# A change to a kernel

A Trainium2 kernel in Tile for eight cores. Each change is traced through the code before it is run; then its result is given, and at the end why.

## The inputs

From the reference program:

~~~python
D_MODEL = 2048
BATCH = 1
SEQ = 256
DEPTH = 2
CHUNK = 64
QB = 128
HEAD_DIM = 64
A_HEADS = 16
A_KV_HEADS = 4
WINDOW = 128
WINDOW_CHUNKS = WINDOW // CHUNK
B_HEADS = 16
KV_RANK = 256
IDX_HEADS = 8
IDX_DIM = 64
TOPK_MAX = 256
C_HEADS = 16
C_HEAD_DIM = 128
NUM_BUCKETS = 32
MAX_DISTANCE = 128
D_FF = 5632
CONV_W = 3
EPS = 1e-6
N_EVEN = (DEPTH + 1) // 2
N_ODD = DEPTH // 2
EVEN_SPLITS = (A_HEADS * HEAD_DIM, A_KV_HEADS * HEAD_DIM, A_KV_HEADS * HEAD_DIM,
               B_HEADS * HEAD_DIM, KV_RANK, IDX_HEADS * IDX_DIM, IDX_DIM, IDX_HEADS)
EVEN_IN = sum(EVEN_SPLITS)
MIX_WIDTH_EVEN = (A_HEADS + B_HEADS) * HEAD_DIM
MIX_WIDTH_ODD = C_HEADS * C_HEAD_DIM
kernel_name = 'hybrid_chunk_causal_swa_dsa_stickbreak_convffn'
_drawn_inputs = setup_float32
def setup_float32(seed: int = 0) -> dict:
    key = jax.random.key(0)
    ks = jax.random.split(key, 21)
    D = D_MODEL
    def nrm(k, shape, scale):
        return jax.random.normal(k, shape, jnp.float32) * scale
    return {
        'x': nrm(ks[0], (BATCH, SEQ, D), 1.0),
        'c': nrm(ks[1], (BATCH, D), 1.0),
        'rel_bias': nrm(ks[2], (NUM_BUCKETS, A_HEADS + B_HEADS), 0.5),
        'ada_w': nrm(ks[3], (DEPTH, D, 6 * D), D ** -0.5),
        'ada_b': nrm(ks[4], (DEPTH, 6 * D), 0.02),
        'norm_mix_g': 1.0 + nrm(ks[5], (DEPTH, D), 0.02),
        'norm_ffn_g': 1.0 + nrm(ks[6], (DEPTH, D), 0.02),
        'ev_w_in': nrm(ks[7], (N_EVEN, D, EVEN_IN), D ** -0.5),
        'ev_kv_norm_g': 1.0 + nrm(ks[8], (N_EVEN, KV_RANK), 0.02),
        'ev_w_uk': nrm(ks[9], (N_EVEN, B_HEADS, HEAD_DIM, KV_RANK), KV_RANK ** -0.5),
        'ev_w_uv': nrm(ks[10], (N_EVEN, B_HEADS, KV_RANK, HEAD_DIM), KV_RANK ** -0.5),
        'ev_sinks': nrm(ks[11], (N_EVEN, A_HEADS), 0.5),
        'ev_w_out': nrm(ks[12], (N_EVEN, MIX_WIDTH_EVEN, D), MIX_WIDTH_EVEN ** -0.5),
        'od_w_in': nrm(ks[13], (N_ODD, D, 3 * MIX_WIDTH_ODD), D ** -0.5),
        'od_w_out': nrm(ks[14], (N_ODD, MIX_WIDTH_ODD, D), MIX_WIDTH_ODD ** -0.5),
        'ffn_w_up': nrm(ks[15], (DEPTH, D, 2 * D_FF), D ** -0.5),
        'ffn_conv_w': nrm(ks[16], (DEPTH, CONV_W, 2 * D_FF), CONV_W ** -0.5),
        'ffn_conv_b': nrm(ks[17], (DEPTH, 2 * D_FF), 0.02),
        'ffn_w_down': nrm(ks[18], (DEPTH, D_FF, D), D_FF ** -0.5),
        'final_g': 1.0 + nrm(ks[19], (D,), 0.02),
    }
def setup_float32(seed=0):
    import zlib
    import numpy as np
    out = dict(_drawn_inputs(seed))
    spreads = {}
    factors = {'norm_mix_g': 3.079,
     'norm_ffn_g': 3.011,
     'ev_kv_norm_g': 8.0,
     'ev_sinks': 64.0,
     'ffn_conv_b': 3.607,
     'final_g': 8.296}
    for name, (base, spread) in spreads.items():
        noise = np.random.default_rng([zlib.crc32(name.encode()), seed]).standard_normal(out[name].shape)
        drawn = base * np.exp(spread * noise) if base else spread * noise
        out[name] = __import__('jax').numpy.asarray(drawn.astype(out[name].dtype))
    for name, factor in factors.items():
        out[name] = (out[name] * factor).astype(out[name].dtype)
    return out
def setup_inputs():
    return {k: jnp.asarray(v).astype(jnp.bfloat16) for k, v in setup_float32(0).items()}
~~~

## The kernel

This version passes the check below.

~~~python
import numpy as np
import ml_dtypes
from concourse import mybir, masks
import concourse.bass as bass
BF, F32, F16 = mybir.dt.bfloat16, mybir.dt.float32, mybir.dt.float16
AF = mybir.ActivationFunctionType
OP = mybir.AluOpType
AX = mybir.AxisListType
ET = mybir.EngineType
EPS = 1e-6
OFF = (0, 128, 320, 448, 576, 256)
NEG = -1e30
_RUNS = [(15, 165),
         (14, 27), (13, 18), (12, 14), (11, 9), (10, 7), (9, 4), (8, 4), (7, 1), (6, 1), (5, 1), (4, 1), (3, 1), (2, 1), (1, 1), (0, 1), (17, 1), (18, 1), (19, 1), (20, 1), (21, 1), (22, 1), (23, 1), (24, 4), (25, 4), (26, 7), (27, 9), (28, 14), (29, 18), (30, 27), (31, 38)]
_BUCKETS = [b for b, n in _RUNS for _ in range(n)]
def input_shard_spec():
    a = ("core_a", "core_b", "hbm")
    return {
        "x": (None, None, a),
        "norm_mix_g": (None, a), "norm_ffn_g": (None, a), "final_g": (a,),
        "ev_w_uk": (None, a, None, None), "ev_w_uv": (None, a, None, None), "ev_sinks": (None, a),
        "ev_w_out": (None, None, a), "od_w_out": (None, None, a),
        "ffn_w_down": (None, a, None),
    }
def _tables():
    k = np.arange(128)
    ident = np.eye(128)
    anti = np.eye(128)[::-1]
    nlow = -(k[:, None] >= k[None, :]).astype(np.float32)
    strict = (k[:, None] < k[None, :]).astype(np.float32)
    dmask = np.where(k[:, None] < k[None, :], 0.0, NEG)
    ones = np.ones((128, 128))
    tab = np.concatenate([ident, anti, nlow, strict, dmask, ones, -ones], axis=1)
    onehot = np.zeros((32, 384))
    onehot[np.array(_BUCKETS), np.arange(384)] = 1.0
    ch = np.arange(256) // 64
    valid = np.where(ch[None, :] <= ch[:, None], 0.0, NEG).astype(np.float32)
    sel = np.tile(np.eye(32), (4, 1))
    pick = np.zeros((4, 2, 16, 2, 2, 8))
    for h in range(4):
        for b in range(2):
            for g in range(2):
                pick[h, b, :, g, b, 4 * g + h] = 8.0 ** -1.5
    spread = np.zeros((128, 128))
    spread[:16] = np.tile(np.eye(16), (1, 8))
    sel = np.ascontiguousarray(np.concatenate([sel, pick.reshape(128, 32), spread], axis=1)).astype(np.float32)
    bf = lambda a: np.ascontiguousarray(a).astype(ml_dtypes.bfloat16)
    return bf(tab), bf(onehot), np.ascontiguousarray(valid), sel
def kernel(tc, ins, outs):
    nc = tc.nc
    V, S, T, G, SP = nc.vector, nc.scalar, nc.tensor, nc.gpsimd, nc.sync
    out = outs[0]
    assert len(_BUCKETS) == 384
    tab_np, onehot_np, valid_np, sel_np = _tables()
    tab_d, onehot_d, valid_d, sel_d = [nc.inline_tensor(a, name=n) for a, n in ((tab_np, "tab_d"), (onehot_np, "onehot_d"), (valid_np, "valid_d"), (sel_np, "sel_d"))]
    from contextlib import ExitStack
    with ExitStack() as es:
        P = es.enter_context(tc.sbuf_pool(name="p", bufs=1))
        W = es.enter_context(tc.sbuf_pool(name="w", bufs=1))
        A = es.enter_context(tc.sbuf_pool(name="a", bufs=2))
        PS = es.enter_context(tc.psum_pool(name="ps", bufs=1))
        def pt(shape, dt, name):
            return P.tile(shape, dt, name=name)
        def at(shape, dt, name, bufs=2):
            size = (4 if dt == F32 else 2) * int(np.prod(shape[1:]))
            for lim, n in ((512, 8), (1024, 8), (2048, 5)):
                if size <= lim and size > lim // 8:
                    t = A.tile([128, lim // 4], F32, name=name, tag=f"t{lim}", bufs=n)[0:shape[0]]
                    if dt != F32:
                        t = t.bitcast(dt)
                    t = t[:, 0:int(np.prod(shape[1:]))]
                    if len(shape) == 3:
                        t = t.rearrange("p (a b) -> p a b", a=shape[1])
                    return t
            return A.tile(shape, dt, name=name, tag=name, bufs=bufs)
        def ps(dt=F32, tag="mm", bufs=4, n=None):
            n = n or (512 if dt == F32 else 1024)
            return PS.tile([128, n], dt, name="ps_" + tag, tag=tag, bufs=bufs)
        def pss():
            return ps(tag="st", bufs=2)
        def psa(dt=F32):
            return ps(dt=dt, tag="at", bufs=2)
        es.enter_context(tc.manual_schedule(engines={ET.PE, ET.SP}))
        S.preload_act_table_set("natural_log_exp_and_others")
        recent = []
        ahead, split = [4], [1]
        small = []
        def one(dst, src):
            d = SP.dma_start(out=dst, in_=src)
            if len(recent) >= ahead[0]:
                tc.add_manual_dep(d.ins, recent[-ahead[0]].ins.name,
                                  mybir.DependencyInfo(mybir.DependencyClass.Sync, mybir.DependencyReason.DATA),
                                  reason="limit the loads in flight")
            recent.append(d)
            if small and len(recent) > 2:
                small.pop(0)()
        def wdma(dst, src, parts=2):
            parts = parts * split[0] if parts == 2 else parts
            n = dst.shape[1] // parts
            for i in range(parts):
                one(dst[:, n * i:n * i + n], src[:, n * i:n * i + n])
        def w4(shape, name, tag="w4"):
            return W.tile(shape, BF, name=name, tag=tag, bufs={"w4": 8, "ada": 4, "dn": 5}[tag])
        def wu(i, name):
            return W.tile([128, 8, (320, 384)[i]], BF, name=name, tag=f"wu{i}", bufs=4)
        pid = SP.partition_id()
        xin = pt([128, 2, 256], BF, "xin")
        SP.dma_start(out=xin[:], in_=ins["x"][0].rearrange("(t p) f -> p t f", p=128))
        tab = pt([128, 7, 128], BF, "tab")
        S.dma_start(out=tab[:, 0], in_=tab_d[:, 0:128])
        c16 = pt([16, 128], BF, "c16")
        S.dma_start(out=c16[:], in_=ins["c"][0].rearrange("(k p) -> k p", p=128))
        ident, anti, nlow, strict, dmask, ones, nones = [tab[:, i] for i in range(7)]
        rows = pt([18, 256], BF, "rows")
        SP.dma_start(out=rows[0:12], in_=ins["ada_b"].rearrange("l (j f) -> (l j) f", j=6)[:, bass.ds(pid * 256, 256)])
        def later(dst, src):
            def go():
                with nc.allow_non_contiguous_dma(reason="small columns"):
                    SP.dma_start(out=dst, in_=src)
            small.append(go)
        S.dma_start(out=rows[12:14], in_=ins["norm_mix_g"][:, :])
        S.dma_start(out=rows[14:16], in_=ins["norm_ffn_g"][:, :])
        S.dma_start(out=rows[16:17], in_=ins["final_g"].rearrange("(o f) -> o f", o=1))
        S.dma_start(out=rows[17:18], in_=ins["ev_kv_norm_g"][:, :])
        rb = pt([32, 4], BF, "rb")
        oneh = pt([32, 384], BF, "oneh")
        selt = pt([128, 192], F32, "selt")
        sel, pick, spread = selt[:, 0:32], selt[:, 32:64].rearrange("p (g c) -> p g c", g=2), selt[0:16, 64:192]
        valid = pt([32, 256], F32, "valid")
        sinks = pt([128, 2], BF, "sinks")
        later(rb[:, 0:2], ins["rel_bias"][:, bass.ds(pid * 2, 2)])
        later(rb[:, 2:4], ins["rel_bias"][:, bass.ds(pid * 2 + 16, 2)])
        later(sinks[:], ins["ev_sinks"][:, :].broadcast_to([128, 2]))
        later(oneh[:], onehot_d[:])
        later(tab[:, 1:7], tab_d[:, 128:896].rearrange("p (n f) -> p n f", f=128))
        later(selt[:], sel_d[:])
        for hb in range(2):
            later(valid[16 * hb:16 * hb + 16], valid_d[bass.ds(pid * 16 + hb * 128, 16), :])
        uk = pt([128, 256], BF, "uk")
        later(uk[:], ins["ev_w_uk"][0].rearrange("h d r -> (h d) r"))
        uv = pt([128, 2, 2, 64], BF, "uv")
        for t in range(2):
            later(uv[:, t], ins["ev_w_uv"][0].rearrange("h (t p) d -> p t h d", p=128)[:, t])
        cvr = pt([16, 832], BF, "cvr")
        cw_v = ins["ffn_conv_w"].rearrange("l t (g f) -> (l t g) f", g=2)
        cb_v = ins["ffn_conv_b"].rearrange("l (g f) -> (l g) f", g=2)
        later(cvr[0:12, 0:704], cw_v[:, bass.ds(pid * 704, 704)])
        later(cvr[12:16, 0:704], cb_v[:, bass.ds(pid * 704, 704)])
        ada_v = ins["ada_w"].rearrange("l (k p) (j f) -> p l k j f", p=128, j=6)
        def load_ada(l, j):
            ts = []
            for i in range(2):
                t = w4([128, 8, 256], f"ada{l}{j}{i}", "ada")
                wdma(t[:], ada_v[:, l, 8 * i:8 * i + 8, j, bass.ds(pid * 256, 256)])
                ts.append(t)
            return ts
        ada_t = {}
        for j in (1, 0):
            ada_t[0, j] = load_ada(0, j)
        win = ins["ev_w_in"][0].rearrange("(k p) f -> p k f", p=128)
        w_ix = pt([128, 2, 584], BF, "w_ix")
        wdma(w_ix[:], ins["ev_w_in"][0][bass.ds(pid * 256, 256), 2816:3400].rearrange("(k p) f -> p k f", p=128), parts=1)
        w_cl = [w4([128, 8, 256], f"w_cl{i}") for i in range(2)]
        for i in range(2):
            wdma(w_cl[i][:], win[:, 8 * i:8 * i + 8, 2560:2816])
        kvg = pid // 2
        w_kv = w4([128, 16, 128], "w_kv")
        w_qa = w4([128, 16, 128], "w_qa")
        w_qb = w4([128, 16, 128], "w_qb")
        wdma(w_qa[:], win[:, :, bass.ds(pid * 128, 128)], parts=4)
        wdma(w_kv[:, :, 0:64], win[:, :, bass.ds(kvg * 64 + 1024, 64)])
        wdma(w_kv[:, :, 64:128], win[:, :, bass.ds(kvg * 64 + 1280, 64)])
        wdma(w_qb[:], win[:, :, bass.ds(pid * 128 + 1536, 128)], parts=4)
        def load_out(name, src):
            v = src.rearrange("(k p) f -> p k f", p=128)
            ts = []
            for i in range(2):
                t = w4([128, 8, 256], f"{name}{i}")
                wdma(t[:], v[:, 8 * i:8 * i + 8])
                ts.append(t)
            return ts
        up_v = ins["ffn_w_up"].rearrange("l (k p) (g f) -> p l k g f", p=128, g=2)
        def load_up(l, ps_=(0, 1)):
            ts = {}
            for i in ps_:
                c0, cn_ = ((0, 320), (320, 384))[i]
                for g in range(2):
                    for kc in range(2):
                        n = f"up{l}{i}{g}{kc}"
                        t = wu(i, n)
                        wdma(t[:], up_v[:, l, 8 * kc:8 * kc + 8, g, bass.ds(pid * 704 + c0, cn_)], parts=4)
                        ts[i, g, kc] = t
            return ts
        def up_w(up, g, k, c0, n):
            i = 0 if c0 < 320 else 1
            c0 -= 320 * i
            return up[i, g, k // 8][:, k % 8, c0:c0 + n]
        dn5 = pt([128, 2048], BF, "dn5")
        V.memset(dn5[64:128], 0.0)
        def load_down(l):
            ts = []
            for k in range(6):
                n = 128 if k < 5 else 64
                t = w4([128, 2048], f"dn{l}{k}", "dn") if k < 5 else dn5
                wdma(t[0:n], ins["ffn_w_down"][l, OFF[k]:OFF[k] + n])
                ts.append(t)
            return ts
        ada_t[0, 2] = load_ada(0, 2)
        w_out0 = load_out("wo", ins["ev_w_out"][0])
        ada_t[0, 4] = load_ada(0, 4)
        ada_t[0, 3] = load_ada(0, 3)
        up0 = load_up(0)
        dn0 = load_down(0)
        ada_t[0, 5] = load_ada(0, 5)
        for j in (1, 0):
            ada_t[1, j] = load_ada(1, j)
        identh = pt([128, 128], F16, "identh")
        V.tensor_copy(identh[:], ident)
        identf = pt([128, 128], F32, "identf")
        V.tensor_copy(identf[:], ident)
        ones8 = pt([8, 128], F32, "ones8")
        V.memset(ones8[:], 1.0)
        onesb = pt([128, 1], BF, "onesb")
        V.memset(onesb[:], 1.0)
        ones1 = pt([128, 1], F32, "ones1")
        V.memset(ones1[:], 1.0)
        epst = pt([128, 1], F32, "epst")
        V.memset(epst[:], EPS)
        def stt(out_, in0, scalar, in1, op0, op1):
            V.scalar_tensor_tensor(out=out_, in0=in0, scalar=scalar, in1=in1, op0=op0, op1=op1)
        HM = pt([128, 8, 2, 256], F16, "HM")
        HL = pt([128, 8, 2, 256], BF, "HL")
        HF = pt([128, 8, 2, 256], F16, "HF")
        FR = HL[:].rearrange("p a b f -> p (a b f)").rearrange("p (h c R f) -> p h c R f", h=2, c=2, R=8)
        FIN = HM[:].rearrange("p a b f -> p (a b f)").bitcast(BF).rearrange("p (h c R f) -> p h c R f", h=2, c=2, R=8)
        SSQ = pt([8, 4, 128], F32, "SSQ")
        WIP = pt([16, 8, 2, 8], F32, "WIP")
        MK = pt([128, 2, 256], BF, "MK")
        FS = pt([128, 2, 8, 1], F32, "FS")
        OB = pt([128, 2, 8, 2, 128], F16, "OB")
        OBv = [OB[:, h] for h in range(2)]
        QIP = OB[0:64].rearrange("p a b c d -> p (a b c d)").bitcast(F32).rearrange("p (R h b q) -> p R h b q", R=8, h=8, b=2)
        KIP = HL[0:64].rearrange("p a b f -> p (a b f)").bitcast(F32).rearrange("p (R k) -> p R k", R=8)
        groups = [list(range(8))]
        shared = [HM[:], HL[:], HF[:], OB[:], SSQ[:], WIP[:], MK[:], FS[:]]
        cc = es.enter_context(tc.collective(replica_groups=groups, shared_outs=shared, sems=44))
        used = [0]
        def bcast(dst, src, **kw):
            sem = cc.sems[used[0]]
            used[0] += 1
            cc.remote_dma_broadcast_einops(dst, src, remote_sem=sem, **kw)
            cc.wait_inc(sem, 16, acquire=[dst])
        x = pt([128, 2, 256], F32, "x")
        pst = ps(dt=BF)
        for ft in range(2):
            for t in range(2):
                T.transpose(pst[:, ft * 256 + t * 128: ft * 256 + t * 128 + 128], xin[:, t, ft * 128:ft * 128 + 128], ident)
        V.tensor_copy(x[:].rearrange("p a b -> p (a b)"), pst[:, 0:512])
        def norm_sq(hb, full=False):
            n = 256 if full else 128
            sl = slice(128 * hb, 128 * hb + n)
            sq = at([128, 2, n], F32 if full else BF, "sq")
            for ft in range(2):
                V.tensor_tensor(out=sq[:, ft], in0=x[:, ft, sl], in1=x[:, ft, sl], op=OP.mult)
            return sq
        def norm_ssq(sq, slot, full=False):
            n = 256 if full else 128
            p = pss()
            for ft in range(2):
                T.matmul(p[0:1, 0:n], ones1[:] if full else onesb[:], sq[:, ft], start=(ft == 0), stop=(ft == 1))
            r = at([1, n], F32, "ssqrow")
            V.tensor_copy(r, p[0:1, 0:n])
            dst = SSQ[:, slot:slot + n // 128].rearrange("p a b -> p (a b)")
            bcast(dst, r, repeat="R p f -> S (R p) f")
            return dst
        def rstd_bc(src, n):
            p = pss()
            T.matmul(p[:, 0:n], ones8[:], src, start=True, stop=True)
            rs = at([128, n], F32, "rs")
            S.activation(rs, p[:, 0:n], AF.Ln, bias=epst[:], scale=1.0 / 2048)
            S.activation(rs, rs, AF.Exp, scale=-0.5)
            return rs
        src = norm_ssq(norm_sq(0, True), 0, True)
        cols = pt([128, 2, 18], F32, "cols")
        pst = ps(dt=BF)
        for ft in range(2):
            T.transpose(pst[:, ft * 32:ft * 32 + 18], rows[:, ft * 128:ft * 128 + 128], ident[0:18, 0:18])
        V.tensor_copy(cols[:], pst[:, 0:64].rearrange("p (a b) -> p a b", a=2)[:, :, 0:18])
        pst = ps()
        T.matmul(pst[0:4, 0:384], rb[:], oneh[:], start=True, stop=True)
        ubf = pt([4, 384], BF, "ubf")
        V.tensor_copy(ubf[:], pst[0:4, 0:384])
        u_d = tc.dram_tile([4, 384], BF, name="u_d")
        S.dma_start(out=u_d[:], in_=ubf[:])
        BT = pt([128, 4, 256], BF, "BT")
        ud = u_d[:]
        S.dma_start(out=BT[:], in_=bass.AP(ud.tensor, ud.offset, [[1, 128], [384, 4], [1, 256]]))
        cf = pt([16, 128], F32, "cf")
        t1 = pt([16, 128], F32, "t1")
        V.tensor_copy(cf[:], c16[:])
        V.tensor_scalar(out=t1[:], in0=cf[:], scalar1=-80.0, scalar2=None, op0=OP.max)
        S.activation(t1[:], t1[:], AF.Exp, scale=-1.0)
        S.activation(t1[:], t1[:], AF.Ln, bias=1.0)
        S.activation(t1[:], t1[:], AF.Exp, scale=-1.0)
        V.tensor_tensor(out=cf[:], in0=cf[:], in1=t1[:], op=OP.mult)
        pc = pss()
        T.matmul(pc[:, 0:16], cf[:], identf[0:16, 0:16], start=True, stop=True)
        cact = pt([128, 16, 2], F16, "cact")
        V.tensor_copy(cact[:, :, 0], pc[:, 0:16])
        V.tensor_tensor(out=cact[:, :, 1], in0=pc[:, 0:16], in1=cact[:, :, 0], op=OP.subtract)
        mods = pt([128, 12, 2], F32, "mods")
        gsc = pt([128, 4, 2], F32, "gsc")
        def mod(l, j):
            ts = ada_t[l, j]
            pm = pss()
            n = 2 if l == 0 and j < 2 else 1
            for ft in range(2):
                for k in range(16):
                    T.matmul(pm[:, n * ft:n * ft + n], ts[k // 8][:, k % 8, ft * 128:ft * 128 + 128], cact[:, k, 0:n],
                             start=(k == 0), stop=(k == 15))
            m = mods[:, l * 6 + j]
            if n == 2:
                V.tensor_reduce(out=m, in_=pm[:, 0:4].rearrange("p (a b) -> p a b", b=2), axis=AX.X, op=OP.add)
                V.tensor_tensor(out=m, in0=m, in1=cols[:, :, l * 6 + j], op=OP.add)
            else:
                V.tensor_tensor(out=m, in0=pm[:, 0:2], in1=cols[:, :, l * 6 + j], op=OP.add)
            if j in (1, 4):
                n = (12 if j == 1 else 14) + l
                stt(gsc[:, 2 * l + j // 4], m, 1.0, cols[:, :, n], OP.add, OP.mult)
        def M(l, j, ft):
            return mods[:, l * 6 + j, ft:ft + 1]
        def norm_h(src, l, which, hb, dst):
            sl = slice(128 * hb, 128 * hb + 128)
            rs = rstd_bc(src, 128)
            hf = at([128, 2, 128], F32, "hf")
            hi = at([128, 2, 128], F16, "hi")
            for ft in range(2):
                stt(hf[:, ft], x[:, ft, sl], gsc[:, 2 * l + which, ft:ft + 1], rs, OP.mult, OP.mult)
            S.activation(hi[:, 0], hf[:, 0], AF.Identity, bias=M(l, 3 * which, 0))
            V.tensor_scalar(out=hi[:, 1], in0=hf[:, 1], scalar1=M(l, 3 * which, 1), scalar2=None, op0=OP.add)
            bcast(dst[:, :, :, sl], hi, repeat="R p t f -> S p R t f")
        mod(0, 1)
        rs0 = rstd_bc(src, 256)
        mod(0, 0)
        V.memset(BT[64:128, 0:2, 192:256], NEG)
        V.memset(BT[0:64, 0:2, 0:64], NEG)
        hf0 = at([128, 2, 256], F32, "hf0")
        hi0 = at([128, 2, 256], F16, "hi0")
        lo0 = at([128, 2, 256], F16, "lo0")
        for ft in range(2):
            stt(hf0[:, ft], x[:, ft], gsc[:, 0, ft:ft + 1], rs0, OP.mult, OP.mult)
            S.activation(hi0[:, ft], hf0[:, ft], AF.Identity, bias=M(0, 0, ft))
            stt(lo0[:, ft], hf0[:, ft], M(0, 0, ft), hi0[:, ft], OP.add, OP.subtract)
        bcast(HM[:], hi0, repeat="R p t f -> S p R t f")
        qipv = HF[0:64].rearrange("p a b f -> p (a b f)").bitcast(F32).rearrange("p (b h q) -> p b h q", b=2, h=8)
        qip = [qipv[:, b] for b in range(2)]
        for pr2 in range(2):
            p = ps()
            for i in range(2):
                for n in range(4):
                    c = 128 * (2 * pr2 + i)
                    T.matmul(p[:, 256 * i:256 * i + 256], w_ix[:, n // 2, c:c + 128], (hi0, lo0)[n % 2][:, n // 2],
                             start=(n == 0), stop=(n == 3))
            for b in range(2):
                pv = p[:].rearrange("p (i b q) -> p i b q", i=2, b=2)[:, :, b]
                dv = qip[b][:, 4 * pr2:4 * pr2 + 4].rearrange("p (i o) q -> p i o q", o=2)
                S.activation(dv[:, :, 0], pv[0:64], AF.Copy)
                V.tensor_copy(dv[:, :, 1], pv[64:128])
        p = ps()
        for n in range(4):
            T.matmul(p[0:64, 0:256], w_ix[:, n // 2, 512:576], (hi0, lo0)[n % 2][:, n // 2], start=(n == 0), stop=(n == 3))
        for b in range(2):
            for n in range(4):
                T.matmul(p[:, 256 + 8 * b:264 + 8 * b], (hi0, lo0)[n % 2][:, n // 2, 128 * b:128 * b + 128], w_ix[:, n // 2, 576:584],
                         start=(n == 0), stop=(n == 3))
        kip = at([64, 256], F32, "kip")
        V.tensor_copy(kip, p[0:64, 0:256])
        wip = at([128, 2, 8], F32, "wip")
        V.tensor_copy(wip[:].rearrange("p a b -> p (a b)"), p[:, 256:272])
        for b in range(2):
            bcast(QIP[:, :, :, b], qip[b], rearrange="R d h (S q) -> S d R h q")
        bcast(KIP, kip, repeat="R d k -> S d R k")
        bcast(WIP[:], wip[:], rearrange="R (S q) b h -> S q R b h")
        sinkf = pt([128, 2], F32, "sinkf")
        nsink = pt([128, 2], F32, "nsink")
        V.tensor_copy(sinkf[:], sinks[:])
        V.tensor_scalar(out=nsink[:], in0=sinkf[:], scalar1=-1.0, scalar2=None, op0=OP.mult)
        ukT = pt([128, 2, 128], BF, "ukT")
        pst = ps(dt=BF)
        for t in range(2):
            T.transpose(pst[:, t * 128:t * 128 + 128], uk[:, t * 128:t * 128 + 128], ident)
        V.tensor_copy(ukT[:].rearrange("p a b -> p (a b)"), pst[:, 0:256])
        for i in range(2):
            V.tensor_copy(cvr[:, 704 + 64 * i:768 + 64 * i], cvr[:, 256:320])
        cw = pt([128, 7, 16], F32, "cw")
        pst = ps(dt=BF)
        for j in range(6):
            c0 = OFF[j] if j < 5 else 704
            T.transpose(pst[:, j * 16:j * 16 + 16], cvr[:, c0:c0 + 128], ident[0:16, 0:16])
        V.tensor_copy(cw[:, 0:6].rearrange("p a b -> p (a b)"), pst[:, 0:96])
        for g in range(2):
            V.tensor_copy(cw[64 * g:64 * g + 64, 6, 0:8], cw[64 * g:64 * g + 64, 5, g:16:2])
        def conv_cols(l, j, g):
            if j < 5:
                return [cw[:, j, l * 6 + t * 2 + g:l * 6 + t * 2 + g + 1] for t in range(3)] + \
                       [cw[:, j, 12 + 2 * l + g:13 + 2 * l + g]]
            return [cw[:, 6, l * 3 + t:l * 3 + t + 1] for t in range(3)] + [cw[:, 6, 6 + l:7 + l]]
        KA = [pt([128, 256], F16, f"KA{h}") for h in range(2)]
        KB = [pt([128, 256], F16, f"KB{h}") for h in range(2)]
        for h in range(2):
            V.memset(KA[h][64 * (1 - h):64 * (1 - h) + 64], 0.0)
            V.memset(KB[h][64 * (1 - h):64 * (1 - h) + 64], 0.0)
        VA = pt([128, 2, 192], F16, "VA")
        VB = pt([128, 2, 192], F16, "VB")
        V.memset(VA[:], 0.0)
        V.memset(VB[:], 0.0)
        cn = pt([128, 2, 256], F16, "cn")
        qa = pt([128, 256], F16, "qa")
        qb = pt([128, 256], F16, "qb")
        kvgc = cols[:, :, 17]
        ALL = slice(0, 256)
        st = {}
        def hk(H, k, sl):
            return H[:, k // 2, k % 2, sl]
        def l0_scores():
            QIs = at([64, 256], F32, "QIs")
            V.tensor_reduce(out=QIs, in_=QIP.rearrange("p R h b q -> p (h b q) R"), axis=AX.X, op=OP.add)
            pk = pss()
            for R in range(8):
                T.matmul(pk[0:64, 0:128], identf[0:64, 0:64], KIP[:, R, 0:128], start=(R == 0), stop=(R == 7))
            KIs = at([64, 256], F32, "KIs")
            S.activation(KIs[:, 0:128], pk[0:64, 0:128], AF.Copy)
            V.tensor_reduce(out=KIs[:, 128:256], in_=KIP[:, :, 128:256].rearrange("p R k -> p k R"), axis=AX.X, op=OP.add)
            w16 = at([16, 16], F32, "w16")
            V.tensor_reduce(out=w16[:], in_=WIP[:].rearrange("p R b h -> p (b h) R"), axis=AX.X, op=OP.add)
            pw = pss()
            T.matmul(pw[:, 0:16], spread, w16[:], start=True, stop=True)
            we = at([128, 2, 16], F32, "we")
            for g in range(2):
                V.tensor_tensor(out=we[:, g], in0=pw[:, 0:16], in1=pick[:, g], op=OP.mult)
            wv = at([128, 2], F32, "wv")
            V.tensor_reduce(out=wv[:], in_=we[:], axis=AX.X, op=OP.add)
            p = psa()
            for g in range(2):
                T.matmul(p[:, 256 * g:256 * g + 256], QIs[:, 128 * g:128 * g + 128], KIs, start=True, stop=True)
            r = at([128, 2, 256], F32, "ridx")
            for g in range(2):
                V.tensor_scalar(out=r[:, g], in0=p[:, 256 * g:256 * g + 256], scalar1=0.0, scalar2=wv[:, g:g + 1], op0=OP.max, op1=OP.mult)
            st["r"] = r
        def l0_topk():
            r = st["r"]
            p2 = psa()
            for g in range(2):
                T.matmul(p2[0:32, 0:256], sel, r[:, g], start=(g == 0), stop=(g == 1))
            sc = at([32, 256], F32, "sc")
            V.tensor_tensor(out=sc, in0=p2[0:32, 0:256], in1=valid[:], op=OP.add)
            for i in range(8):
                m8 = at([32, 8], F32, "m8")
                V.max(out=m8[:], in_=sc)
                V.match_replace(out=sc, in_to_replace=m8[:], in_values=sc, imm_value=-3e38)
            V.tensor_scalar(out=sc, in0=sc, scalar1=-2e38, scalar2=NEG, op0=OP.is_gt, op1=OP.mult)
            mb = at([32, 256], BF, "mb")
            V.tensor_tensor(out=mb, in0=sc, in1=valid[:], op=OP.add)
            bcast(MK[:, 0, 0:128], mb[0:16, 0:128], repeat="R p f -> S (R p) f")
            bcast(MK[:, 1], mb[16:32], repeat="R p f -> S (R p) f")
        def l0_proj_c():
            pcl = ps()
            for rt in range(2):
                for k in range(16):
                    T.matmul(pcl[:, 256 * rt:256 * rt + 256], w_cl[k // 8][:, k % 8, 128 * rt:128 * rt + 128], hk(HM, k, ALL),
                             start=(k == 0), stop=(k == 15))
            craw = at([128, 2, 256], F32, "craw")
            csq = at([128, 2, 256], BF, "csq")
            S.activation(craw.rearrange("p a b -> p (a b)"), pcl[:], AF.Copy)
            S.activation(csq, craw, AF.Square)
            st["craw"], st["csq"] = craw, csq
        def l0_norm_c():
            craw, csq = st["craw"], st["csq"]
            p = pss()
            for rt in range(2):
                T.matmul(p[:, 0:256], ones, csq[:, rt], start=(rt == 0), stop=(rt == 1))
            rs = at([128, 256], F32, "crs")
            S.activation(rs, p[:, 0:256], AF.Ln, bias=epst[:], scale=1.0 / 256)
            S.activation(rs, rs, AF.Exp, scale=-0.5)
            for rt in range(2):
                stt(cn[:, rt], craw[:, rt], kvgc[:, rt:rt + 1], rs, OP.mult, OP.mult)
        def l0_proj_a():
            pq = ps()
            for k in range(16):
                T.matmul(pq[:, 0:256], w_qa[:, k], hk(HM, k, ALL), start=(k == 0), stop=(k == 15))
            S.activation(qa[:], pq[:, 0:256], AF.Copy, scale=0.125)
            for k in range(16):
                T.matmul(pq[:, 256:512], w_kv[:, k], hk(HM, k, ALL), start=(k == 0), stop=(k == 15))
            kv = at([128, 256], F16, "kvt")
            S.activation(kv, pq[:, 256:512], AF.Copy)
            S.activation(KA[0][0:64, :], pq[0:64, 256:512], AF.Copy)
            S.activation(KA[1][64:128, :], pq[0:64, 256:512], AF.Copy)
            pv = psa(F16)
            for b in range(2):
                T.transpose(pv[:, 128 * b:128 * b + 128], kv[:, 128 * b:128 * b + 128], identh[:])
            V.tensor_copy(VA[:, :, 64:128], pv[:, 0:256].rearrange("p (b f) -> p b f", b=2)[:, :, 64:128])
        def l0_proj_b():
            pq = ps()
            for k in range(16):
                T.matmul(pq[:, 0:256], w_qb[:, k], hk(HM, k, ALL), start=(k == 0), stop=(k == 15))
            S.activation(qb[:], pq[:, 0:256], AF.Copy, scale=0.125)
            pk = ps()
            for rt in range(2):
                T.matmul(pk[:, 0:256], ukT[:, rt], cn[:, rt], start=(rt == 0), stop=(rt == 1))
            for b in range(2):
                for rt in range(2):
                    T.matmul(pk[:, 256 + 128 * b:384 + 128 * b], cn[:, rt, 128 * b:128 * b + 128], uv[:, rt].rearrange("p h d -> p (h d)"),
                             start=(rt == 0), stop=(rt == 1))
            for h in range(2):
                S.activation(KB[h][64 * h:64 * h + 64, :], pk[64 * h:64 * h + 64, 0:256], AF.Copy)
                S.activation(VB[:, :, 128 * h:128 * h + 64],
                             pk[:, 256:512].rearrange("p (b f) -> p b f", b=2)[:, :, 64 * h:64 * h + 64], AF.Copy)
        opay = [None, None]
        def attend_s(hb, q, K, bt, dsa):
            nk = 128 * (hb + 1)
            sco = psa()
            sv = sco[:, 0:2 * nk].rearrange("p (h k) -> p h k", h=2)
            for h in range(2):
                T.matmul(sv[:, h], q[:, 128 * hb:128 * hb + 128], K[h][:, 0:nk], start=True, stop=False)
                if dsa:
                    T.matmul(sv[:, h], ident, MK[:, hb, 0:nk], start=False, stop=False)
                T.matmul(sv[:, h], anti, BT[:, bt + h, 256 - nk:256], start=False, stop=True)
            nm = at([128, 2], F32, "nm")
            V.tensor_reduce(out=nm[:], in_=sv, axis=AX.X, op=OP.max, negate=True)
            if not dsa:
                V.tensor_tensor(out=nm[:], in0=nm[:], in1=nsink[:], op=OP.min)
            pr = at([128, 2, 256], F16, "pr")
            den = at([128, 2], F32, "den")
            for h in range(2):
                S.activation(pr[:, h, 0:nk], sv[:, h], AF.Exp, bias=nm[:, h:h + 1], accum_out=den[:, h:h + 1])
            if not dsa:
                es_ = at([128, 2], F32, "es")
                V.tensor_tensor(out=es_[:], in0=nm[:], in1=sinkf[:], op=OP.add)
                S.activation(es_[:], es_[:], AF.Exp)
                V.tensor_tensor(out=den[:], in0=den[:], in1=es_[:], op=OP.add)
            V.reciprocal(out=den[:], in_=den[:])
            for h in range(2):
                if dsa:
                    V.tensor_scalar(out=pr[:, h, 0:nk], in0=pr[:, h, 0:nk], scalar1=den[:, h:h + 1], scalar2=None, op0=OP.mult)
                else:
                    S.activation(pr[:, h, 0:nk], pr[:, h, 0:nk], AF.Copy, scale=den[:, h:h + 1])
            return pr
        def attend_o(hb, pr, Vp, vcols, slot):
            nkt = hb + 1
            nk = 128 * nkt
            ptp = psa(F16)
            for h in range(2):
                for kt in range(nkt):
                    c = (h * nkt + kt) * 128
                    T.transpose(ptp[:, c:c + 128], pr[:, h, 128 * kt:128 * kt + 128], identh[:])
            pT = at([128, 4, 128], F16, "pT")
            if slot == 0:
                S.activation(pT[:, 0:2 * nkt].rearrange("p a b -> p (a b)"), ptp[:, 0:2 * nk], AF.Copy)
            else:
                V.tensor_copy(pT[:, 0:2 * nkt].rearrange("p a b -> p (a b)"), ptp[:, 0:2 * nk])
            po = pss()
            n = 0
            for h in range(2):
                for kt in range(nkt):
                    T.matmul(po[:, 0:128], Vp[:, kt, vcols[h]:vcols[h] + 128], pT[:, h * nkt + kt],
                             start=(n == 0), stop=(n == 2 * nkt - 1))
                    n += 1
            if slot == 0:
                opay[hb] = at([128, 2, 128], F16, "opay")
            S.activation(opay[hb][:, slot], po[:, 0:128], AF.Copy)
            if slot == 1:
                bcast(OBv[hb], opay[hb], repeat="R p t f -> S p R t f")
        def mix_out(l, hb, w):
            sl = slice(128 * hb, 128 * hb + 128)
            p = ps()
            for ft in range(2):
                for k in range(16):
                    R, t = (k % 8, k // 8) if l == 0 else (k // 2, k % 2)
                    T.matmul(p[:, 128 * ft:128 * ft + 128], w[k // 8][:, k % 8, 128 * ft:128 * ft + 128], OBv[hb][:, R, t],
                             start=(k == 0), stop=(k == 15))
            for ft in range(2):
                stt(x[:, ft, sl], p[:, 128 * ft:128 * ft + 128], M(l, 2, ft), x[:, ft, sl], OP.mult, OP.add)
        mid = [pt([128, 6, 128], F16, f"mid{h}") for h in range(2)]
        for h in range(2):
            V.memset(mid[h][64:128, 5], 0.0)
        pend = []
        turn = [0]
        def pu():
            turn[0] += 1
            return psa() if turn[0] % 3 == 2 else ps()
        def ffn_up(l, hb, up, js, hook=None, flush=False):
            lo = 0 if hb == 0 else 126
            n = 128 if hb == 0 else 130
            off = n - 128
            def tap(p, acc, c, d):
                if hb == 0:
                    stt(acc[:, d:128], p[:, 0:128 - d], c, acc[:, d:128], OP.mult, OP.add)
                else:
                    stt(acc, p[:, 2 - d:130 - d], c, acc, OP.mult, OP.add)
            def first(p, acc, cs):
                S.activation(acc, p[:, off:off + 128], AF.Identity, scale=cs[2], bias=cs[3])
            def clamp(g, np_):
                t = at([128, 128], F32, "gt")
                V.tensor_scalar(out=t[0:np_], in0=g, scalar1=-80.0, scalar2=None, op0=OP.max)
                return t[0:np_]
            def later_gate(dst, t, g, v):
                pend.append(lambda: V.tensor_tensor(out=v, in0=g, in1=v, op=OP.mult))
                pend.append(lambda: V.tensor_tensor(out=dst, in0=v, in1=t, op=OP.mult))
            def step():
                if pend:
                    pend.pop(0)()
            for j in js:
                p = pu()
                if j == 5:
                    for k in range(16):
                        for g in range(2):
                            T.matmul(p[64 * g:64 * g + 64, 0:n], up_w(up, g, k, OFF[5], 64), hk(HF, k, slice(lo, lo + n)),
                                     start=(k == 0), stop=(k == 15))
                else:
                    for k in range(16):
                        T.matmul(p[:, 0:n], up_w(up, 0, k, OFF[j], 128), hk(HF, k, slice(lo, lo + n)),
                                 start=(k == 0), stop=(k == 15))
                if hook:
                    hook()
                    hook = None
                acc = at([128, 128], F32, "acc0")[:]
                cs = conv_cols(l, j, 0)
                first(p, acc, cs)
                tap(p, acc, cs[1], 1)
                step()
                tap(p, acc, cs[0], 2)
                step()
                acc1 = at([128, 128], F32, "acc1")[:]
                if j == 5:
                    t = clamp(acc[0:64], 64)
                    V.tensor_copy(acc1[0:64], acc[64:128])
                    S.activation(t, t, AF.Exp, scale=-1.0)
                    S.activation(t, t, AF.Ln, bias=1.0)
                    S.activation(t, t, AF.Exp, scale=-1.0)
                    later_gate(mid[hb][0:64, 5], t, acc[0:64], acc1[0:64])
                    continue
                t = clamp(acc, 128)
                p = pu()
                for k in range(16):
                    T.matmul(p[:, 0:n], up_w(up, 1, k, OFF[j], 128), hk(HF, k, slice(lo, lo + n)),
                             start=(k == 0), stop=(k == 15))
                cs = conv_cols(l, j, 1)
                first(p, acc1, cs)
                S.activation(t, t, AF.Exp, scale=-1.0)
                S.activation(t, t, AF.Ln, bias=1.0)
                S.activation(t, t, AF.Exp, scale=-1.0)
                tap(p, acc1, cs[1], 1)
                tap(p, acc1, cs[0], 2)
                later_gate(mid[hb][:, j], t, acc, acc1)
            if flush:
                step()
                step()
        pays = {}
        def ffn_down(l, hb, c, dn, qs=(0, 1)):
            if 0 in qs:
                pays[hb, c] = at([128, 8, 128], BF, "pay")
            pay = pays[hb, c]
            for q in qs:
                p = ps()
                for i, k in enumerate((0, 1, 5, 2, 3, 4)):
                    wk = dn[k][:].rearrange("p (s c f) -> p c s f", c=2, f=128)
                    T.matmul(p[:].rearrange("p (s f) -> p s f", s=4), mid[hb][:, k], wk[:, c, 4 * q:4 * q + 4],
                             start=(i == 0), stop=(i == 5))
                dst = pay[:, 4 * q:4 * q + 4].rearrange("p a b -> p (a b)")
                if q == 0:
                    S.activation(dst, p[:], AF.Copy)
                else:
                    V.tensor_copy(dst, p[:])
            if 1 in qs:
                bcast(FR[:, hb, c], pay[:], rearrange="R p S f -> S p R f")
        def ffn_sum(l, hb, c):
            sl = slice(128 * hb, 128 * hb + 128)
            p = pss()
            for R in range(8):
                T.matmul(p[:, 0:128], FR[:, hb, c, R], ident, start=(R == 0), stop=(R == 7))
            stt(x[:, c, sl], p[:, 0:128], M(l, 5, c), x[:, c, sl], OP.mult, OP.add)
        KT = pt([128, 2, 256], F16, "KT")
        VC = pt([128, 2, 256], F16, "VC")
        QT = [None, None]
        def l1_q(hb, wq, hook=None):
            sl = slice(128 * hb, 128 * hb + 128)
            QT[hb] = at([128, 2, 128], F16, "QT")
            pq = ps()
            for h in range(2):
                for k in range(16):
                    T.matmul(pq[:, 128 * h:128 * h + 128], wq[k // 8][:, k % 8, 128 * h:128 * h + 128], hk(HM, k, sl),
                             start=(k == 0), stop=(k == 15))
                if hook and h == 0:
                    hook()
            S.activation(QT[hb].rearrange("p a b -> p (a b)"), pq[:, 0:256], AF.Copy, scale=128.0 ** -0.5)
        def l1_k(hb, wk):
            sl = slice(128 * hb, 128 * hb + 128)
            pk = ps()
            for h in range(2):
                for k in range(16):
                    T.matmul(pk[:, 128 * h:128 * h + 128], wk[k // 8][:, k % 8, 128 * h:128 * h + 128], hk(HM, k, sl),
                             start=(k == 0), stop=(k == 15))
            V.tensor_copy(KT[:, :, sl], pk[:, 0:256].rearrange("p (a b) -> p a b", a=2))
        def l1_v(hb, wv, hook=None):
            sl = slice(128 * hb, 128 * hb + 128)
            pv = ps()
            for k in range(16):
                T.matmul(pv[:, 0:256], hk(HM, k, sl), wv[k // 8][:, k % 8], start=(k == 0), stop=(k == 15))
                if hook and k == 8:
                    hook()
            V.tensor_copy(VC[:, hb], pv[:, 0:256])
        def l1_s(hb):
            nkt = hb + 1
            n = 2 * nkt * 128
            pz = psa()
            for kt in range(nkt):
                for h in range(2):
                    c = (2 * kt + h) * 128
                    T.matmul(pz[:, c:c + 128], KT[:, h, 128 * kt:128 * kt + 128], QT[hb][:, h], start=True, stop=True)
            e = at([128, 512], F32, "e")
            S.activation(e[:, 0:n], pz[:, 0:n], AF.Abs)
            S.activation(e[:, 0:n], e[:, 0:n], AF.Exp, scale=-1.0)
            S.activation(e[:, 0:n], e[:, 0:n], AF.Ln, bias=1.0)
            sp = at([128, 4, 128], F16, "sp")
            stt(sp[:, 0:2 * nkt].rearrange("p a b -> p (a b)"), pz[:, 0:n], 0.0, e[:, 0:n], OP.max, OP.add)
            for h in range(2):
                V.tensor_tensor(out=sp[:, 2 * hb + h], in0=sp[:, 2 * hb + h], in1=strict, op=OP.mult)
            st["sp", hb] = sp
        def l1_o(hb):
            nkt = hb + 1
            n = 2 * nkt * 128
            sp = st["sp", hb]
            pa = psa()
            for kt in range(nkt):
                for h in range(2):
                    c = (2 * kt + h) * 128
                    o = pa[:, c:c + 128]
                    T.matmul(o, KT[:, h, 128 * kt:128 * kt + 128], QT[hb][:, h], start=True, stop=False)
                    if kt == hb:
                        T.matmul(o, ident, dmask, start=False, stop=False)
                    else:
                        T.matmul(o, nones, sp[:, 2 * hb + h], start=False, stop=False)
                    T.matmul(o, nlow, sp[:, 2 * kt + h], start=False, stop=True)
            st["pa", hb] = pa
        def l1_v_o(hb):
            nkt = hb + 1
            n = 2 * nkt * 128
            pa = st["pa", hb]
            a = at([128, 4, 128], F16, "aw")
            S.activation(a[:, 0:2 * nkt].rearrange("p a b -> p (a b)"), pa[:, 0:n], AF.Exp)
            po = pss()
            for h in range(2):
                for kt in range(nkt):
                    T.matmul(po[:, 128 * h:128 * h + 128], VC[:, kt, 128 * h:128 * h + 128], a[:, 2 * kt + h],
                             start=(kt == 0), stop=(kt == nkt - 1))
            op_ = at([128, 2, 128], F16, "opay")
            V.tensor_copy(op_[:].rearrange("p a b -> p (a b)"), po[:, 0:256])
            bcast(OBv[hb], op_[:], repeat="R p t f -> S p R t f")
        def final_ssq(hb):
            sl = slice(128 * hb, 128 * hb + 128)
            sq = at([128, 2, 128], BF, "sq")
            S.activation(sq[:], x[:, :, sl], AF.Square)
            p = pss()
            for ft in range(2):
                T.matmul(p[:, 0:1], sq[:, ft], ones[:, 0:1], start=(ft == 0), stop=(ft == 1))
            r = at([128, 1], F32, "fssq")
            V.tensor_copy(r[:], p[:, 0:1])
            bcast(FS[:, hb], r[:], repeat="R p o -> S p R o")
        def final_send(hb, c):
            sl = slice(128 * hb, 128 * hb + 128)
            xg = at([128, 128], BF, "xg")
            pf = psa(BF)
            V.tensor_scalar(out=xg, in0=x[:, c, sl], scalar1=cols[:, c, 16:17], scalar2=None, op0=OP.mult)
            T.transpose(pf[:, 0:128], xg, ident)
            xt = at([128, 128], BF, "xt")
            S.activation(xt, pf[:, 0:128], AF.Copy)
            bcast(FIN[:, hb, c], xt, repeat="R p f -> S p R f")
        def final_out(hb):
            s = at([128, 1], F32, "fs")
            V.tensor_reduce(out=s[:], in_=FS[:, hb].rearrange("p r o -> p (r o)"), axis=AX.X, op=OP.add)
            S.activation(s[:], s[:], AF.Ln, bias=epst[:], scale=1.0 / 2048)
            S.activation(s[:], s[:], AF.Exp, scale=-0.5)
            o = w4([128, 2048], f"o{hb}")
            ov = o[:].rearrange("p (R c f) -> p c R f", R=8, c=2)
            V.tensor_scalar(out=ov[:, 0], in0=FIN[:, hb, 0], scalar1=s[:], scalar2=None, op0=OP.mult)
            V.tensor_scalar(out=ov[:, 1, 0:5], in0=FIN[:, hb, 1, 0:5], scalar1=s[:], scalar2=None, op0=OP.mult)
            S.activation(ov[:, 1, 5:8], FIN[:, hb, 1, 5:8], AF.Copy, scale=s[:])
            SP.dma_start(out=out[0, 128 * hb:128 * hb + 128, :], in_=o[:])
        l0_proj_c()
        l0_scores()
        l0_topk()
        l0_norm_c()
        mod(0, 2)
        l0_proj_a()
        l0_proj_b()
        pa0 = attend_s(0, qa, KA, 0, False)
        pa1 = attend_s(1, qa, KA, 0, False)
        pb0 = attend_s(0, qb, KB, 2, True)
        attend_o(0, pa0, VA, (64, 0), 0)
        pb1 = attend_s(1, qb, KB, 2, True)
        attend_o(0, pb0, VB, (0, 64), 1)
        attend_o(1, pa1, VA, (64, 0), 0)
        attend_o(1, pb1, VB, (0, 64), 1)
        mix_out(0, 0, w_out0)
        s0 = norm_ssq(norm_sq(0), 2)
        mod(0, 4)
        mod(0, 3)
        norm_h(s0, 0, 1, 0, HF)
        odv = ins["od_w_in"][0].rearrange("(k p) (j f) -> p k j f", p=128, j=3)
        od = []
        for j in range(3):
            ts = []
            for i in range(2):
                t = w4([128, 8, 256], f"od{j}{i}")
                wdma(t[:], odv[:, 8 * i:8 * i + 8, j, bass.ds(pid * 256, 256)])
                ts.append(t)
            od.append(ts)
        ahead[0], split[0] = 5, 2
        up1 = load_up(1, (0,))
        w_out1 = load_out("wo1", ins["od_w_out"][0])
        ada_t[1, 2] = load_ada(1, 2)
        ada_t[1, 4] = load_ada(1, 4)
        ada_t[1, 3] = load_ada(1, 3)
        up1.update(load_up(1, (1,)))
        es.enter_context(tc.manual_schedule(engines={ET.Activation, ET.DVE}))
        S_ = {}
        def go(name, slot):
            def f():
                S_[name] = norm_ssq(S_[name], slot)
            return f
        mix_out(0, 1, w_out0)
        S_["b"] = norm_sq(1)
        go("b", 3)()
        ffn_up(0, 0, up0, [0])
        ffn_up(0, 0, up0, [1], lambda: norm_h(S_["b"], 0, 1, 1, HF))
        ffn_up(0, 0, up0, [5, 2, 3, 4])
        ffn_up(0, 1, up0, [0, 1, 5], flush=True)
        ffn_down(0, 0, 0, dn0)
        ffn_down(0, 0, 1, dn0)
        ffn_up(0, 1, up0, [2], flush=True)
        mod(0, 5)
        ffn_sum(0, 0, 0)
        ffn_sum(0, 0, 1)
        S_["a"] = norm_sq(0)
        ffn_up(0, 1, up0, [3], go("a", 0))
        mod(1, 1)
        mod(1, 0)
        ffn_up(0, 1, up0, [4], flush=True)
        ffn_down(0, 1, 0, dn0, [0])
        norm_h(S_["a"], 1, 0, 0, HM)
        ffn_down(0, 1, 0, dn0, [1])
        ffn_down(0, 1, 1, dn0)
        dn1 = load_down(1)
        ada_t[1, 5] = load_ada(1, 5)
        l1_q(0, od[0])
        ffn_sum(0, 1, 0)
        l1_k(0, od[1])
        ffn_sum(0, 1, 1)
        S_["b"] = norm_sq(1)
        l1_v(0, od[2], go("b", 1))
        l1_s(0)
        mod(1, 2)
        norm_h(S_["b"], 1, 0, 1, HM)
        l1_o(0)
        l1_v_o(0)
        l1_k(1, od[1])
        mix_out(1, 0, w_out1)
        S_["a"] = norm_sq(0)
        mod(1, 4)
        l1_q(1, od[0], go("a", 2))
        mod(1, 3)
        l1_v(1, od[2], lambda: norm_h(S_["a"], 1, 1, 0, HF))
        l1_s(1)
        l1_o(1)
        ffn_up(1, 0, up1, [0])
        ffn_up(1, 0, up1, [1], lambda: l1_v_o(1))
        ffn_up(1, 0, up1, [5], flush=True)
        mix_out(1, 1, w_out1)
        S_["b"] = norm_sq(1)
        ffn_up(1, 0, up1, [2], go("b", 3))
        ffn_up(1, 0, up1, [3], lambda: norm_h(S_["b"], 1, 1, 1, HF))
        ffn_up(1, 0, up1, [4])
        ffn_up(1, 1, up1, [0, 1, 5], flush=True)
        ffn_down(1, 0, 0, dn1)
        ffn_down(1, 0, 1, dn1)
        ffn_up(1, 1, up1, [2], flush=True)
        mod(1, 5)
        ffn_sum(1, 0, 0)
        ffn_sum(1, 0, 1)
        ffn_up(1, 1, up1, [3], lambda: final_ssq(0))
        ffn_up(1, 1, up1, [4], flush=True)
        final_send(0, 0)
        final_send(0, 1)
        ffn_down(1, 1, 0, dn1)
        ffn_down(1, 1, 1, dn1)
        ffn_sum(1, 1, 0)
        final_send(1, 0)
        ffn_sum(1, 1, 1)
        final_ssq(1)
        final_send(1, 1)
        final_out(0)
        final_out(1)
~~~

## The check

Each version is built for the chip and then run in the instruction-level simulator with its race detector on. The run must end, and the outputs must be finite and agree with the reference within bounds. A version can fail by a data race, a semaphore race, a deadlock, NaN or inf, wrong values, a read of memory that it has not written, or a refusal by the build. The simulator fills memory that was never written with NaN and refuses most reads of bytes that still belong to an earlier tile. Tile gives a tile its slot at its first write; tiles of one tag take their slots in the order in which the code first writes them, while other ready work may be reordered; a deadlock over slots is found when the kernel is built.

## Change 1, to the kernel above

~~~diff
--- before.py
+++ after.py
@@ -592,15 +592,18 @@
             lo = 0 if hb == 0 else 126
             n = 128 if hb == 0 else 130
             off = n - 128
-            def tap(p, acc, c, d):
+            def tap(p, acc, c, d, dst=None):
+                dst = acc if dst is None else dst
                 if hb == 0:
-                    stt(acc[:, d:128], p[:, 0:128 - d], c, acc[:, d:128], OP.mult, OP.add)
+                    stt(dst[:, d:128], p[:, 0:128 - d], c, acc[:, d:128], OP.mult, OP.add)
+                    if dst is not acc:
+                        V.tensor_copy(dst[:, 0:d], acc[:, 0:d])
                 else:
-                    stt(acc, p[:, 2 - d:130 - d], c, acc, OP.mult, OP.add)
+                    stt(dst, p[:, 2 - d:130 - d], c, acc, OP.mult, OP.add)
             def first(p, acc, cs):
                 S.activation(acc, p[:, off:off + 128], AF.Identity, scale=cs[2], bias=cs[3])
             def clamp(g, np_):
-                t = at([128, 128], F32, "gt")
+                t = at([128, 128], F16, "gt")
                 V.tensor_scalar(out=t[0:np_], in0=g, scalar1=-80.0, scalar2=None, op0=OP.max)
                 return t[0:np_]
             def later_gate(dst, t, g, v):
@@ -628,30 +631,34 @@
                 first(p, acc, cs)
                 tap(p, acc, cs[1], 1)
                 step()
-                tap(p, acc, cs[0], 2)
+                y = at([128, 128], F16, "y0")[:]
+                tap(p, acc, cs[0], 2, y)
                 step()
                 acc1 = at([128, 128], F32, "acc1")[:]
+                y1 = at([128, 128], F16, "y1")[:]
                 if j == 5:
-                    t = clamp(acc[0:64], 64)
-                    V.tensor_copy(acc1[0:64], acc[64:128])
-                    S.activation(t, t, AF.Exp, scale=-1.0)
-                    S.activation(t, t, AF.Ln, bias=1.0)
-                    S.activation(t, t, AF.Exp, scale=-1.0)
-                    later_gate(mid[hb][0:64, 5], t, acc[0:64], acc1[0:64])
+                    t = clamp(y[0:64], 64)
+                    V.tensor_copy(y1[0:64], y[64:128])
+                    e = at([128, 128], F32, "acce")[0:t.shape[0]]
+                    S.activation(e, t, AF.Exp, scale=-1.0)
+                    S.activation(e, e, AF.Ln, bias=1.0)
+                    S.activation(t, e, AF.Exp, scale=-1.0)
+                    later_gate(mid[hb][0:64, 5], t, y[0:64], y1[0:64])
                     continue
-                t = clamp(acc, 128)
+                t = clamp(y, 128)
                 p = pu()
                 for k in range(16):
                     T.matmul(p[:, 0:n], up_w(up, 1, k, OFF[j], 128), hk(HF, k, slice(lo, lo + n)),
                              start=(k == 0), stop=(k == 15))
                 cs = conv_cols(l, j, 1)
                 first(p, acc1, cs)
-                S.activation(t, t, AF.Exp, scale=-1.0)
-                S.activation(t, t, AF.Ln, bias=1.0)
-                S.activation(t, t, AF.Exp, scale=-1.0)
+                e = at([128, 128], F32, "acce")[0:t.shape[0]]
+                S.activation(e, t, AF.Exp, scale=-1.0)
+                S.activation(e, e, AF.Ln, bias=1.0)
+                S.activation(t, e, AF.Exp, scale=-1.0)
                 tap(p, acc1, cs[1], 1)
-                tap(p, acc1, cs[0], 2)
-                later_gate(mid[hb][:, j], t, acc, acc1)
+                tap(p, acc1, cs[0], 2, y1)
+                later_gate(mid[hb][:, j], t, y, y1)
             if flush:
                 step()
                 step()
@@ -834,11 +841,11 @@
         ffn_up(0, 0, up0, [0])
         ffn_up(0, 0, up0, [1], lambda: norm_h(S_["b"], 0, 1, 1, HF))
         ffn_up(0, 0, up0, [5, 2, 3, 4])
+        mod(0, 5)
         ffn_up(0, 1, up0, [0, 1, 5], flush=True)
         ffn_down(0, 0, 0, dn0)
         ffn_down(0, 0, 1, dn0)
         ffn_up(0, 1, up0, [2], flush=True)
-        mod(0, 5)
         ffn_sum(0, 0, 0)
         ffn_sum(0, 0, 1)
         S_["a"] = norm_sq(0)
@@ -859,11 +866,11 @@
         S_["b"] = norm_sq(1)
         l1_v(0, od[2], go("b", 1))
         l1_s(0)
-        mod(1, 2)
         norm_h(S_["b"], 1, 0, 1, HM)
         l1_o(0)
         l1_v_o(0)
         l1_k(1, od[1])
+        mod(1, 2)
         mix_out(1, 0, w_out1)
         S_["a"] = norm_sq(0)
         mod(1, 4)
~~~

### Trace

1. The hunks, in order.
 - `tap` gains `dst`; for hb 0 it adds `V.tensor_copy(dst[:, 0:d], acc[:, 0:d])`.
 - `clamp` makes `gt` F16.
 - The `ffn_up` body adds `y0`, `y1` (F16) and `acce` (F32). The sigmoid runs through `e`, and the gate takes `y`, `y1`, `t`.
 - `mod(0, 5)` moves before `ffn_up(0, 1, up0, [0, 1, 5], ...)`.
 - `mod(1, 2)` moves after `l1_k(1, od[1])`.

2. Tags and space. `at` computes 128·2 = 256 bytes for F16 and 512 for F32. Both satisfy `size <= lim and size > lim // 8` at lim 512, so every new tile has tag `t512` with 8 slots of 512 bytes. No tag is added and no slot grows, so the space does not change. The F16 form is a bitcast of [128,128] F32 to [128,256], cut to 128 columns, which is in bounds. `t.shape[0]` is 64 or 128, so `e` has the partitions of `t`.

3. Is `y` fully written before it is read? For hb 0, `tap(p, acc, cs[0], 2, y)` writes columns 2..127 from `p[:, 0:126]` and `acc[:, 2:128]`. The copy then writes columns 0..1 from `acc`, which `first` and the d = 1 tap have already finished there. For d = 1 the default gives `dst is acc`, so no copy is made. For hb 1 the whole `y` is written from `p[:, 0:128]` with `acc`. `y1` is the same. In j = 5, `V.tensor_copy(y1[0:64], y[64:128])` writes exactly the 64 partitions that the gate later reads. `e` is written by the first Exp over the partitions of `t`. Every read has a writer.

4. Does j = 5 read an unwritten `acc1`? It now calls `at(..., "acc1")` but neither writes nor reads the tile. A slot comes at the first write, so this tile takes none. How the builder treats a tile that is never accessed is not printed, and no printed line makes it fail.

5. Can the 8 slots of `t512` deadlock? First writes for an ordinary j run acc, y, t, acc1, e, y1: six tiles, numbered 0 to 5. Two gate closures stay in `pend`, reading y, y1 and then y1, t. The next j writes acc (6), runs the first closure at `step()`, writes y (7), and runs the second. Before tile 8, t, the old tap, the last reader of old acc (0), is past. Before tile 9, acc1, the first closure, the last reader of old y (1), is already issued. Before tile 10, e, the second closure, which reads old t (2), is also issued. Before tile 11, y1, the tap of old acc1 (3) is long past.

6. The worst case is a hook between two j's. In `ffn_up(0, 0, up0, [1], lambda: norm_h(...))` old t, y and y1 are pending when the hook writes rs (6) and hi (7). Next acc is tile 8, over old acc (0), which is free. Then the first closure is issued, which frees old y (1), and y is tile 9. Counted without fixed slots, t, y, y1, rs, hi, acc and the new y make 7, within 8. The `l1_v_o(1)` hook adds only `opay` to this tag, since `aw` is 1024 bytes. The `go("b", 3)` hook follows a flush, so nothing is pending there.

7. j = 5 writes acc, y, t, y1, e: five tiles. The next j has acc (5), y (6), t (7), then acc1 (8), and old acc is free. Both closures of j = 5 have been issued by then. In `[5, 2, 3, 4]` without a flush, the last pair waits across `mod(0, 5)`, which takes no `t512` tile, and is popped in the next `ffn_up`. Each j pushes two closures and pops two, and `flush=True` pops the remaining two. Every slot wait therefore points at an instruction earlier in the code, which suits the manual order on Activation and DVE.

8. New operands. The DVE `stt` has one PSUM input `p`, one SBUF input `acc` and an F16 SBUF output. The 4-byte dtype rule for VectorE writes applies only in PSUM, so the narrow write is legal. The gate's inputs start in one quadrant: `y[0:64]` with `y1[0:64]`, or the full 128 partitions. The copy from partition 64 to partition 0 has one input. No accumulating reduction is narrowed, because PSUM and `acc` remain F32 and only the final tap rounds.

9. Do the F16 steps overflow? `t` is at least −80, and exp(80) ≈ 5.5e34 goes to `e`, which is F32; so does ln(1+e). Only exp(−ln), between 0 and 1, lands in F16. A strongly negative gate may underflow towards zero, where the true product is also tiny. The normalised input has gain about 3 times (1 + scale), with scale spread near 0.6. The convolution output then has a spread of a few units and extremes of a few tens. Products reach some thousands, below 65504.

10. Precision: y, y1, their product and the sigmoid are each rounded to 11 significant bits, and `mid` was already F16. The payload from `ffn_down` is BF16, which is coarser. The added error is below a rounding that the kernel already carries.

11. In place and same-engine order. The closure `out=v, in0=g, in1=v` overlaps exactly, element for element. The Trainium skill warns that the DRAIN after every VectorE op does not protect a same-engine read after write. Here the y pieces, the copy and the clamp are tracked tile accesses that receive semaphores. On Activation, `e` to `e` to `t` is tracked likewise, and `t` was written by DVE before.

12. `mod(0, 5)` earlier. Its weights use tag `ada`, four slots. Loads fill (0,1) s0-1, (0,0) s2-3, (0,2) s0-1, (0,4) s2-3, (0,3) s0-1, (0,5) s2-3. The last waits for `mod(0, 4)`, which is already issued. The SP loads ahead of it, `up0` and `dn0`, are the first users of their slots, so none waits for `ffn_up`. `M(0, 5, c)` is read only in `ffn_sum`, later.

13. `mod(1, 2)` later. The chain continues with (1,1) s0-1, (1,0) s2-3, (1,2) s0-1, (1,4) s2-3, (1,3) s0-1. So the SP load of (1,3) now waits until after `l1_k(1, od[1])`. Does anything before that point need a later SP load? Of `l1_o(0)`, `l1_v_o(0)` and `l1_k(1)`, only the last reads `od`, which is loaded ahead of (1,3); so is `w_out1`. Behind (1,3) sit the second part of `up1`, `dn1` and (1,5), all used after `mix_out(1, 0)`. Could broadcasts be stuck behind SP? The issuing engine of `bcast` is not printed. However, broadcasts traced after the (1,3) load, such as those of `ffn_down(0, 0, ...)`, already had to finish before the old `mod(1, 2)`, so a blocking SP order would have stopped the earlier version too. `M(1, 2, ft)` is first read in `mix_out(1, 0)`, right after the moved call.

14. PSUM: both `mod` calls take `pss`, tag `st` with two banks, evacuated by the following V add. At the new places neighbouring `pss` users are evacuated earlier in DVE or Activation order, so no cycle arises. `pu()` and its turn count are unchanged.

15. No step left a fault. The riskiest new access is the delayed gate read of `t`, `y`, `y1` while six tiles per j turn over eight slots. It is closed by the two `step()` calls, which precede the reuse of those slots. The unaccessed `acc1` at j = 5 and F16 rounding are small residual doubts. The forecast is a pass.

Verdict before the run: it passes the check (chance of passing: 88 in 100).

### Result

The version passed the check.

## Why change 1 passed

A near version produced NaN or inf:

~~~text
concourse.bass_interp.WorkerFailure: Worker process crashed during simulation: 1 (exit code 1), 2 (exit code 1), 3 (exit code 1), 4 (exit code 1), 5 (exit code 1), 7 (exit code 1)
Worker 1 raised bass_rust.NonfiniteError: gt_1165 has 73 nonfinite elements, 0.445556640625%
(The other workers' errors are in this exception's `raised`, and on stderr.)
~~~

From that version to this one:

~~~diff
--- before.py
+++ after.py
@@ -640,7 +640,8 @@
                     t = clamp(y[0:64], 64)
                     V.tensor_copy(y1[0:64], y[64:128])
-                    S.activation(t, t, AF.Exp, scale=-1.0)
-                    S.activation(t, t, AF.Ln, bias=1.0)
-                    S.activation(t, t, AF.Exp, scale=-1.0)
+                    e = at([128, 128], F32, "acce")[0:t.shape[0]]
+                    S.activation(e, t, AF.Exp, scale=-1.0)
+                    S.activation(e, e, AF.Ln, bias=1.0)
+                    S.activation(t, e, AF.Exp, scale=-1.0)
                     later_gate(mid[hb][0:64, 5], t, y[0:64], y1[0:64])
                     continue
@@ -652,7 +653,8 @@
                 cs = conv_cols(l, j, 1)
                 first(p, acc1, cs)
-                S.activation(t, t, AF.Exp, scale=-1.0)
-                S.activation(t, t, AF.Ln, bias=1.0)
-                S.activation(t, t, AF.Exp, scale=-1.0)
+                e = at([128, 128], F32, "acce")[0:t.shape[0]]
+                S.activation(e, t, AF.Exp, scale=-1.0)
+                S.activation(e, e, AF.Ln, bias=1.0)
+                S.activation(t, e, AF.Exp, scale=-1.0)
                 tap(p, acc1, cs[1], 1)
                 tap(p, acc1, cs[0], 2, y1)
~~~

The riskiest place is the sigmoid, because `clamp` now makes `gt` an F16 tile. The clamp lets arguments down to -80 through, so the first `AF.Exp` with `scale=-1.0` can reach exp(80), about 5.5e34. F32 holds that; F16 ends at 65504, which exp passes at an argument near 11.1.

In this version that intermediate goes to `e = at([128, 128], F32, "acce")[0:t.shape[0]]`. For the values of this run, `S.activation(e, e, AF.Ln, bias=1.0)` brings it back below 80, still in F32. Only `S.activation(t, e, AF.Exp, scale=-1.0)` writes F16, and its result lies between 0 and 1.

The near version kept `S.activation(t, t, AF.Exp, scale=-1.0)` in place on the F16 tile. The message names that tile: `gt_1165 has 73 nonfinite elements, 0.445556640625%`. 73 of 128·128 = 16384 elements is exactly that share, so a few strongly negative gate values overflowed. The message does not name the instruction, but the passing version computes the same gates and they are finite; from a finite gate the clamp, the Ln and the last Exp give finite results, so only the first Exp can leave the range of F16. The two versions differ only in these sigmoid lines of the j = 5 and ordinary branches.

The rule is the range of F16, from the code's dtypes and the message. In the passing kernel the in-place chain was safe because `gt` was F32.

On a chip. No chip run of this version is shown, and a pass in the simulator leaves that open.

The trace in hindsight. The forecast was right. Step 9 decided it: it put exp(80) and the Ln result in F32 `e` and left only the last Exp in F16.

Step 6 is true where it says "The `go("b", 3)` hook follows a flush, so nothing is pending there", as `ffn_up(1, 0, up1, [2], go("b", 3))` follows `[5], flush=True`. Its list of hooks is incomplete: `go("a", 0)` and `final_ssq(0)`, both on `[3]`, also follow a flush, while the omitted `norm_h` on `[3]` of layer 1 follows an unflushed `[2]` and repeats the worst case that the step counts.

Step 9's gate spread and step 10's rounding claim were estimates; the pass shows only that for these inputs nothing overflowed and the outputs stayed within bounds. Step 13 left the unprinted issuing engine of `bcast` open and argued without it; step 4 rested on unprinted builder behaviour.

To carry over. When a scratch tile of an exp/ln/exp sigmoid is narrowed to F16, check each intermediate against 65504 at the clamp bound, not only the final value.
